# A change to a kernel

A Trainium2 kernel in raw Bass. Each change is traced through the code before it is run; then its result is given, and at the end why.

## The inputs

From the reference program:

~~~python
D_MODEL = 1024
BATCH = 1
SEQ = 1024
DEPTH = 1
DEC_BATCH = 1
DEC_SEQ = 32
PAST_LEN = 512
CHUNK = 64
HEAD_DIM = 64
FOX_HEADS = 8
SWA_HEADS = 8
SWA_KV_HEADS = 2
SWA_GROUP = SWA_HEADS // SWA_KV_HEADS
WINDOW = 128
WIN_CHUNKS = WINDOW // CHUNK
NUM_BUCKETS = 32
MAX_DISTANCE = 128
D_FF = 2816
CONV_W = 3
Q_BLOCK = 128
RMS_EPS = 1e-6
FORGET_BIAS_INIT = 3.0
FOX_W = FOX_HEADS * HEAD_DIM
SWA_W = SWA_HEADS * HEAD_DIM
SWA_KV_W = SWA_KV_HEADS * HEAD_DIM
IN_W = 3 * FOX_W + FOX_HEADS + SWA_W + 2 * SWA_KV_W + 2 * D_MODEL
SCALE = HEAD_DIM ** -0.5
kernel_name = 'hybrid_fox_swa_convffn_stream'
_drawn_inputs = setup_inputs
def setup_inputs(seed: int = 0) -> dict:
    key = jax.random.key(seed)
    ks = jax.random.split(key, 24)
    def nrm(k, shape, scale):
        return jax.random.normal(k, shape, jnp.float32) * scale
    return {
        'x_prompt': nrm(ks[0], (BATCH, SEQ, D_MODEL), 1.0),
        'x_sample': nrm(ks[1], (DEC_BATCH, DEC_SEQ, D_MODEL), 1.0),
        'cache_fox_k': nrm(ks[2], (DEPTH, DEC_BATCH, PAST_LEN, FOX_HEADS, HEAD_DIM), 1.0),
        'cache_fox_v': nrm(ks[3], (DEPTH, DEC_BATCH, PAST_LEN, FOX_HEADS, HEAD_DIM), 1.0),
        'cache_fox_logf': jax.nn.log_sigmoid(FORGET_BIAS_INIT + nrm(ks[4], (DEPTH, DEC_BATCH, PAST_LEN, FOX_HEADS), 1.0)),
        'cache_swa_k': nrm(ks[5], (DEPTH, DEC_BATCH, WINDOW, SWA_KV_HEADS, HEAD_DIM), 1.0),
        'cache_swa_v': nrm(ks[6], (DEPTH, DEC_BATCH, WINDOW, SWA_KV_HEADS, HEAD_DIM), 1.0),
        'state_ffn_conv': nrm(ks[7], (DEPTH, DEC_BATCH, CONV_W - 1, D_FF), 1.0),
        'rel_bias': nrm(ks[8], (NUM_BUCKETS, SWA_HEADS), 0.5),
        'norm_mix_pre': 1.0 + nrm(ks[9], (DEPTH, D_MODEL), 0.05),
        'norm_mix_post': 1.0 + nrm(ks[10], (DEPTH, D_MODEL), 0.05),
        'norm_ffn_pre': 1.0 + nrm(ks[11], (DEPTH, D_MODEL), 0.05),
        'norm_ffn_post': 1.0 + nrm(ks[12], (DEPTH, D_MODEL), 0.05),
        'w_in': nrm(ks[13], (DEPTH, D_MODEL, IN_W), D_MODEL ** -0.5),
        'fox_f_bias': FORGET_BIAS_INIT + nrm(ks[14], (DEPTH, FOX_HEADS), 0.5),
        'swa_sinks': nrm(ks[15], (DEPTH, SWA_HEADS), 0.5),
        'w_proj_fox': nrm(ks[16], (DEPTH, FOX_W, D_MODEL), FOX_W ** -0.5),
        'w_proj_swa': nrm(ks[17], (DEPTH, SWA_W, D_MODEL), SWA_W ** -0.5),
        'w_o': nrm(ks[18], (DEPTH, D_MODEL, D_MODEL), D_MODEL ** -0.5),
        'w_up': nrm(ks[19], (DEPTH, D_MODEL, 2 * D_FF), D_MODEL ** -0.5),
        'conv_w': nrm(ks[20], (DEPTH, CONV_W, D_FF), CONV_W ** -0.5),
        'conv_b': nrm(ks[21], (DEPTH, D_FF), 0.02),
        'w_down': nrm(ks[22], (DEPTH, D_FF, D_MODEL), D_FF ** -0.5),
    }
def setup_inputs(seed=0):
    import zlib
    import numpy as np
    out = dict(_drawn_inputs(seed))
    spreads = {}
    factors = {'swa_sinks': 8.0, 'conv_b': 4.812}
    for name, (base, spread) in spreads.items():
        noise = np.random.default_rng([zlib.crc32(name.encode()), seed]).standard_normal(out[name].shape)
        drawn = base * np.exp(spread * noise) if base else spread * noise
        out[name] = jnp.asarray(drawn.astype(out[name].dtype))
    for name, factor in factors.items():
        out[name] = (out[name] * factor).astype(out[name].dtype)
    return out
~~~

## The kernel

This version passes the check below. Parts that the changes do not touch are left out, as marked.

~~~python
import numpy as np
import concourse.bass as bass
from concourse import mybir
F32 = mybir.dt.float32
F32R = mybir.dt.float32r
ALU = mybir.AluOpType
ACT = mybir.ActivationFunctionType
AX = mybir.AxisListType
P = 128
D = 1024
KT = D // P
SEQ, DEC, PAST, WIN = 1024, 32, 512, 128
TOK = SEQ + DEC
NT = SEQ // P
# ... lines 15 to 19 left out
FT = FF // P
# ... lines 21 to 33 left out
SLABS = [("f", 0)]
# ... lines 35 to 49 left out
SLAB = {name: n for n, name in enumerate(SLABS)}
# ... lines 51 to 55 left out
S_WS, S_FFN = SLAB["ws", 0], len(SLABS)
NRAW, NSPL = 2, 3
HB = TOK // 2
CB = HB // 2
PLAIN = 3
PRODUCTS = ["P1", "P6", "P2", "P7", "P5", "P4", "P3"]
PLAIN_ORDER = [("u", 0, 0), ("u", 0, 1), ("v", 0, 0), ("v", 0, 1), ("u", 1, 0), ("v", 1, 0), ("u", 1, 1), ("v", 1, 1)]
# ... lines 63 to 69 stand in the diff
def split_tokens(c):
    return c * CH, (CH if c < 2 else CH2P), (0 if c < 2 else DEC)
def width(b, r):
    return SPAN * b + P * (r + 1)
def halves(b, r):
# ... lines 75 to 80 left out
def program(nc, x_prompt, x_sample, cache_fox_k, cache_fox_v, cache_fox_logf, cache_swa_k, cache_swa_v,
            state_ffn_conv, rel_bias, norm_mix_pre, norm_mix_post, norm_ffn_pre, norm_ffn_post, w_in,
            fox_f_bias, swa_sinks, w_proj_fox, w_proj_swa, w_o, w_up, conv_w, conv_b, w_down,
# ... lines 84 to 92 left out
    def place(name, shape, dt=F32, offset=None):
        size = 4 * int(np.prod(shape[1:]))
        o = at[0] if offset is None else offset
        if offset is None:
            at[0] += (size + 31) // 32 * 32
        return nc.alloc_sbuf_tensor_at(name, shape, dt, offset=o), o
# ... lines 99 to 108 left out
    raw, _ = place("raw", [P, NRAW, KT, P])
# ... lines 110 to 117 left out
    R3 = at[0]
    ot32, _ = place("ot32", [P, PAIRS, TOK], offset=R2)
    ktn, o2 = place("ktn", [P, TOK], offset=o_oth)
    vqn, o2 = place("vqn", [P, TOK], offset=o2 + 4 * TOK)
    rowsn, o2 = place("rowsn", [P, NT + 1, P], offset=o2 + 4 * TOK)
# ... lines 123 to 143 left out
    lsr, o2 = place("lsr", [HEADS, 5, TOK], offset=R3 + 16 * D)
    clt, o2 = place("clt", [HEADS, PAST], offset=o2 + 20 * TOK)
    assert o2 + 4 * PAST <= R3 + 44 * D
    cln, o2 = place("cln", [P, 4, HEADS], offset=R3 + 52 * D)
    cvn, o2 = place("cvn", [FT, 6, P], offset=o2 + 128)
    relb, o2 = place("relb", [32, HEADS], offset=o2 + 24 * P)
    oneh, o2 = place("oneh", [32, RELS], offset=o2 + 32)
    relt, o2 = place("relt", [HEADS, RELS], offset=o2 + 4 * RELS)
    ls0, o2 = place("ls0", [HEADS, TOK], offset=o2 + 4 * RELS)
    cum, o2 = place("cum", [HEADS, SEQ + SKEYS], offset=o2 + 4 * TOK)
# ... lines 154 to 157 left out
    fresh, o2 = place("fresh", [P, 512], offset=o_ssb)
    nsc, o2 = place("nsc", [P, 2, SKEYS], offset=o2 + 2048)
    qbd, o2 = place("qbd", [P, PAIRS, P], offset=o2 + 8 * SKEYS)
    ktc, o2 = place("ktc", [P, PAIRS, SKEYS], offset=o2 + 16 * P)
    pss, o2 = place("pss", [P, 2, SKEYS], offset=o2 + 16 * SKEYS)
    pts, o2 = place("pts", [P, 5, P], offset=o2 + 8 * SKEYS)
    assert o2 + 20 * P <= o_gst
    gm, o2 = place("gm", [P, 2, TOK], offset=o_ssb)
# ... lines 166 to 168 left out
    ptw_h, o2 = place("ptw_h", [P, 2, 512], F32R, offset=o_ssb + 32 * SPAN)
    ptw_l, o2 = place("ptw_l", [P, 2, 512], F32R, offset=o2 + 4096)
# ... lines 171 to 173 left out
    kwn, o2 = place("kwn", [P, 2, P], offset=o_oth + 8 * TOK)
    vwn, o2 = place("vwn", [P, 2, P], offset=o2 + 1024)
    kwt, o2 = place("kwt", [P, WKEYS], offset=o2 + 1024)
    bsw, o2 = place("bsw", [P, 2, WKEYS], offset=o2 + 4 * WKEYS)
    qg, o2 = place("qg", [P, P], offset=o2 + 8 * WKEYS)
    psw, o2 = place("psw", [P, 2, WKEYS], offset=o2 + 512)
    ptsw, o2 = place("ptsw", [P, 2, 2, P], offset=o2 + 8 * WKEYS)
    assert o2 + 16 * P <= R3
    m_h, _ = place("m_h", [P, KT, TOK], F32R, offset=R3)
    m_l, _ = place("m_l", [P, KT, TOK], F32R, offset=R3 + 4 * KT * TOK)
    wo = [place(f"wo{k}", [P, 2, D], F32R, offset=R1 + 8 * D * k)[0] for k in range(KT - 1)]
    o2 = R1 + 7 * 8 * D
# ... lines 186 to 188 left out
    assert o2 + 28 * CH <= R2 and CH <= 2 * SPAN
    wo_last_h, o2 = place("wo_last_h", [P, D], F32R, offset=R3 + 8 * KT * TOK)
    assert o2 + 4 * D <= nc.sbuf_usable_end
    wo_last_l = [place(f"wo_last_l{e}", [P, 512], F32R, offset=R1 + 7 * 8 * D + 2048 * e)[0] for e in range(2)]
    xt, o2 = place("xt", [P, 2, D], offset=R2)
    x1, o2 = place("x1", [P, 2, D], offset=o2 + 8 * D)
    h2n, o2 = place("h2n", [P, D], offset=o2 + 8 * D)
    junk2, o2 = place("junk2", [P, D], offset=o2 + 4 * D)
    g_post, o2 = place("g_post", [P, D], offset=o2 + 4 * D)
    g_ffn, o2 = place("g_ffn", [P, D], offset=o2 + 4 * D)
    assert o2 + 4 * D <= R3
    tb = []
    for i in range(3):
        o2 = R1 + 32 * HB * i
        tb.append((place(f"tb{i}_h", [P, 4, HB], F32R, offset=o2)[0], place(f"tb{i}_l", [P, 4, HB], F32R, offset=o2 + 16 * HB)[0],
                   place(f"tb{i}_f", [P, 4, HB], offset=o2 + 16 * HB)[0]))
    o_up = R1 + 96 * HB
    ws_h, o2 = place("ws_h", [P, 4, P], F32R, offset=o_up)
    ws_l, o2 = place("ws_l", [P, 4, P], F32R, offset=o2 + 2048)
    uext, o2 = place("uext", [P, 2, TOK + 4], offset=o2 + 2048)
    uv0, o2 = place("uv0", [P, TOK + GAP], offset=o2 + 8 * (TOK + 4))
    assert o2 + 4 * (TOK + GAP) <= R2
    uv1, o2 = place("uv1", [P, TOK + GAP], offset=R2)
    conv0, o2 = place("conv0", [P, TOK + GAP], offset=o2 + 4 * (TOK + 8))
    p1s, o2 = place("p1s", [P, HB], offset=o2 + 4 * (TOK + 8))
    u2s, o2 = place("u2s", [P, HB], offset=o2 + 4 * HB)
    u3s, o2 = place("u3s", [P, HB], offset=o2 + 4 * HB)
    t1f, o2 = place("t1f", [P, 4, HB], offset=o2 + 4 * HB)
    sw4, o_sw4 = place("sw4", [P, 4, 512], offset=o2 + 16 * HB)
    assert o_sw4 + 8192 <= R3
# ... lines 219 to 226 stand in the diff
        wd_h.append(ring_h[:, i].rearrange("p k c -> p (k c)") if i < NSPL else
                    place(f"wd{i}_h", [P, D], F32R, offset=o2)[0])
        wd_l.append(ring_l[:, i].rearrange("p k c -> p (k c)") if i < NSPL else
                    place(f"wd{i}_l", [P, D], F32R, offset=o2 + 4 * D)[0])
    yraw, o2 = place("yraw", [P, NY, 3 * P], offset=R1)
    yt_h, o2 = place("yt_h", [P, NY, 3 * P], F32R, offset=o2 + 12 * NY * P)
# ... lines 233 to 243 stand in the diff
    ident_in = sem("ident_in")
    gbc_in = sem("gbc_in")
    setup_in = sem("setup_in")
    raw_in = [sem(f"raw_in{i}") for i in range(NRAW)]
# ... lines 248 to 259 left out
    t_free = sem("t_free")
# ... lines 261 to 310 left out
    up_full = sem("up_full")
    up_act = sem("up_act")
    up_dve = sem("up_dve")
    w_high = sem("w_high")
    w_ready = sem("w_ready")
    sums_made = sem("sums_made")
    t_sum = [sem(f"t_sum{i}") for i in range(4)]
    t_hi = [sem(f"t_hi{i}") for i in range(4)]
    t_ready = [sem(f"t_ready{i}") for i in range(4)]
    y_done = sem("y_done")
    y_out = [sem("y_out0"), sem("y_out1")]
# ... lines 322 to 327 stand in the diff
    uext_zero = sem("uext_zero")
    down_full = sem("down_full")
    down_free = sem("down_free")
    fin_in = sem("fin_in")
    fin_sq = sem("fin_sq")
# ... lines 333 to 349 left out
        def link(self, ins):
            ins.then_inc(self.s, 1)
            self.v = self.v + 1
            self.eng.wait_ge(self.s, self.v)
# ... lines 354 to 369 left out
        return len(PLAIN_ORDER) * f + PLAIN_ORDER.index((kind_, t, c)) + 1
    def act_evicted(f, what, c):
        return len(PLAIN_ORDER) * PLAIN + 4 * (f - PLAIN) + dict(p1=0, c11=2)[what] + c + 1
    def dve_evicted(f, what, c):
        return 10 * (f - PLAIN) + 2 * ["u2", "u3", "c22", "c21", "c12"].index(what) + c + 1
# ... lines 375 to 381 stand in the diff
    def prompt_tiles(r):
        return [t for t in ROUNDS[r] if t < NT]
    def pieces(t, c):
        t0 = HB * t + CB * c
        if t0 + CB <= SEQ:
# ... lines 387 to 391 left out
    for n in range(S_FFN):
# ... lines 393 to 399 left out
    for n in range(S_FFN):
# ... lines 401 to 416 left out
        elif s in (-1, 3) or s > NU + 2:
# ... lines 418 to 458 left out
    SW_TI = [T_SWA + sum(sw_turns(i) for i in range(j)) + (j >= KW_STEP - 1) for j in range(len(SWU) + 1)]
    T_KW = SW_TI[KW_STEP - 1] - 1
    T_MIX = SW_TI[-1]
# ... lines 462 to 512 left out
    HALVES = 2 * (NT + 1)
# ... lines 514 to 518 left out
    with nc.Block() as block:
        def flat(slot):
            return slot.rearrange("p k c -> p (k c)")
        @block.sync
        def _(sp):
            def load(n, count_expr, dst, src):
                sp.wait_ge(slab_split, count_expr)
                sp.dma_start(dst, src).then_inc(raw_in[n % NRAW], 16)
            def slab_load(n):
                wait(sp, slab_split, n - NRAW + 1)
# ... lines 529 to 531 left out
                sp.dma_start(dst, src).then_inc(raw_in[n % NRAW], 16)
            for t in range(NT + 1):
                sp.dma_start(xin[0:rows(t), t, :], tok_rows(xp, xs, t)).then_inc(x_in[t], 16)
# ... lines 535 to 538 left out
            with nc.allow_non_contiguous_dma(reason="a few numbers"):
                sp.dma_start(smallf[0:HEADS, 0:1], fox_f_bias.rearrange("a h -> h a")).then_inc(forget_in, 16)
# ... lines 541 to 550 left out
            with nc.allow_non_contiguous_dma(reason="a few numbers"):
                for dst, src in loads:
                    sp.dma_start(dst, src).then_inc(setup_in, 16)
            assert SETUP == 16 * len(loads), len(loads)
            for n in range(3, S_FFN):
                slab_load(n)
            def up_load(f, j):
                n = S_FFN + 2 * f + j
                if f == 0:
                    sp.wait_ge(slab_split, n - NRAW + 1)
                elif f - 1 < PLAIN:
                    sp.wait_ge(slab_split, n - NRAW + 1)
                else:
# ... lines 564 to 576 stand in the diff
            def y_load(j):
                r, k = divmod(j, FT)
                s = j % NY
                if j < NY:
                    sp.wait_ge(up_full, product_done(FT - 1, "P7", 1))
                else:
                    sp.wait_ge(down_read, j - NY + 1)
                if r == 0:
                    sp.wait_ge(y_out[k % 2], 16 * (k // 2 + 1))
                t = prompt_tiles(r)
                sp.dma_start(yraw[:, s, 0:P * len(t)], d_y[k][:, P * t[0]:P * t[0] + P * len(t)]).then_inc(y_in[s], 16)
                if NT in ROUNDS[r]:
                    sp.dma_start(yraw[:, s, 2 * P:2 * P + DEC], d_y[k][:, SEQ + GAP:]).then_inc(y_in[s], 16)
            up_load(0, 0)
            up_load(0, 1)
            up_load(1, 0)
            up_load(1, 1)
            for f in range(FT):
                for j in range(2):
                    if f + 2 < FT:
# ... lines 597 to 608 stand in the diff
                down_load(j)
                if j == 10:
                    sp.wait_ge(up_full, UP_ALL)
                    sp.dma_start(g_fin[:, :], norm_ffn_post.to_broadcast([P, D])).then_inc(fin_in, 16)
                    for s in range(2):
                        sp.wait_ge(x1_out[s], 16 * (5 - s))
                    sp.dma_start(xlast[:, :], tok_rows(y_prompt[0], y_sample[0], NT - 1)).then_inc(x_last, 16)
            sp.wait_ge(misc_dve, MD_TAILS)
            for w in range(2):
                sp.dma_start(cv_p[0, 0, w].rearrange("(f r) -> f r", r=P), tlt[:, w, :]).then_inc(outs, 16)
                sp.dma_start(cv_s[0, 0, w].rearrange("(f r) -> f r", r=P), tlt[:, 2 + w, :]).then_inc(outs, 16)
            for e in range(2):
                cols_e = slice(512 * e, 512 * e + 512)
                sp.wait_ge(last_rows, e + 1)
                sp.dma_start(tok_rows(y_prompt[0], y_sample[0], NT - 1)[:, cols_e], acc[:, NT - 1, cols_e]).then_inc(outs, 16)
            sp.wait_ge(outs, 16 * 6)
            sp.wait_ge(outs_add, 16 * NT)
            sp.wait_ge(outs2, 64)
            sp.wait_ge(kv_out, 64 * (PAIRS + 1))
        def weight_block(f, name):
            n = S_FFN + 2 * f
            ru, rv = flat(raw[:, n % NRAW]), flat(raw[:, (n + 1) % NRAW])
# ... lines 631 to 640 left out
        def _(pool):
            order = Order(pool, pool_seq)
            order.link(nc.gpsimd.memset(zero, 0.0))
            order.link(nc.gpsimd.memset(power, -0.5))
            def split(src, high, low):
                order.link(nc.gpsimd.tensor_tensor(high, src, zero.to_broadcast(list(src.shape)), ALU.add))
                nc.gpsimd.tensor_tensor(low, src, high.bitcast(F32), ALU.subtract).then_inc(slab_split, 1)
# ... lines 648 to 664 left out
            for n in range(S_FFN):
                pool.wait_ge(raw_in[n % NRAW], 16 * (n // NRAW + 1))
                name, k = SLABS[n]
                if name != "wo":
                    if n >= NSPL:
                        pool.wait_ge(chunk_full, slab_end(S_WS if SLABS[n] == ("ws", 3) else n - NSPL))
                    if n == S_F:
                        high, src = ring_h[:, n, :, 0:FLOW], raw[:, n, :, 0:FLOW]
                        order.link(nc.gpsimd.tensor_tensor(high, src, zero.rearrange("p (k c) -> p k c", c=1)
                                                           .to_broadcast([P, KT, FLOW]), ALU.add))
                        nc.gpsimd.tensor_tensor(ring_h[:, n, :, FLOW:FLOW + HEADS], src[:, :, 0:HEADS],
                                                high[:, :, 0:HEADS].bitcast(F32), ALU.subtract).then_inc(slab_split, 1)
# ... lines 677 to 680 left out
                else:
                    pool.wait_ge(wo_high, k + 1)
                    if k == KT - 1:
                        for e in range(2):
                            pool.wait_ge(m_sum, 3 * KT - 3 + e)
                            cols_e = slice(512 * e, 512 * e + 512)
                            nc.gpsimd.tensor_tensor(wo_last_l[e][:, :], flat(raw[:, n % NRAW])[:, cols_e],
                                                    wo_last_h[:, cols_e].bitcast(F32), ALU.subtract
                                                    ).then_inc(slab_split if e else wo_half, 1)
                        continue
                    nc.gpsimd.tensor_tensor(wo[k][:, 1, :], flat(raw[:, n % NRAW]), wo[k][:, 0, :].bitcast(F32),
                                            ALU.subtract).then_inc(slab_split, 1)
            for t in range(NT + 1):
                mix_scales(t)
                if t % 2 and t // 2 < 2:
                    n = S_FFN + t // 2
                    pool.wait_ge(raw_in[n % NRAW], 16 * (n // NRAW + 1))
                    pool.wait_ge(chunk_full, CHUNKS)
                    ring_split(n)
            def plain_slabs(f):
                for j in range(2):
                    n = S_FFN + 2 * f + j
                    pool.wait_ge(raw_in[n % NRAW], 16 * (n // NRAW + 1))
                    if n - NSPL >= S_FFN:
                        g, i = divmod(n - NSPL - S_FFN, 2)
                        pool.wait_ge(up_full, plain_done(g, (6, 7)[i]))
# ... lines 707 to 718 stand in the diff
                    pool.wait_ge(raw_in[(n + i) % NRAW], 16 * ((n + i) // NRAW + 1))
                ru, rv = flat(raw[:, n % NRAW]), flat(raw[:, (n + 1) % NRAW])
                order.link(nc.gpsimd.tensor_tensor(sw4[:, 0, :], rv[:, 0:512], rv[:, 512:1024], ALU.add))
                order.link(nc.gpsimd.tensor_tensor(sw4[:, 1, :], sw4[:, 0, :], ru[:, 0:512], ALU.subtract))
                nc.gpsimd.tensor_tensor(sw4[:, 2, :], ru[:, 0:512], rv[:, 0:512], ALU.subtract)
                nc.gpsimd.tensor_tensor(sw4[:, 3, :], ru[:, 512:1024], sw4[:, 1, :], ALU.subtract).then_inc(sums_made, 1)
            def weight_lows(f):
                for i, name in enumerate(PRODUCTS):
                    pool.wait_ge(w_high, 7 * (f - PLAIN) + i + 1)
                    h, l, x = weight_block(f, name)
# ... lines 729 to 738 stand in the diff
            for f in range(PLAIN, FT):
                weight_sums(f)
                weight_lows(f)
            def add_rows(n):
                t = DOWN[n]
                pool.wait_ge(fin_norm, n + 1)
                pool.dma_start(tok_rows(y_prompt[0], y_sample[0], t), acc[0:rows(t), t, :], accum_op=ALU.add
# ... lines 746 to 749 left out
                pool.wait_ge(fin_eps, n + 1)
                nc.gpsimd.tensor_tensor(stat[0:r, 27 + t:28 + t], stat[0:r, 40 + t:41 + t], power[0:r, :], ALU.pow
                                        ).then_inc(scale_ready, 1)
            for s in range(2):
# ... lines 754 to 761 stand in the diff
                        final_scale(n)
                    if j == at_step + 4:
                        add_rows(n)
            for n in range(len(FINALS), NT + 1):
# ... lines 766 to 769 left out
        def _(pe):
# ... lines 771 to 778 left out
            def dense_chunk(n, c, k_tiles=KT, xh=ht_h, xl=ht_l, col=0, q=None):
                q = position(n, c) if q is None else q
# ... lines 781 to 783 left out
                wh = flat(ring_h[:, s]).rearrange("p (k c) -> p k c", k=k_tiles)
                wl = flat(ring_l[:, s]).rearrange("p (k c) -> p k c", k=k_tiles)
# ... lines 786 to 791 left out
            def transposes(blocks):
                b = tbank(ti[0])
                wait(pe, t_free, ti[0] - (3 if ti[0] < T_PRE else 1))
# ... lines 795 to 799 left out
            def dense_half(n, c, i):
                q = position(n, c)
                if i == 0:
                    pe.wait_ge(slab_split, n + 1)
                    pe.wait_ge(t_free, 6 * (c + 1))
# ... lines 805 to 810 left out
            def forget_dense(c):
                q = position(S_F, c)
                pe.wait_ge(slab_split, S_F + 1)
                pe.wait_ge(t_free, 6 * (c + 1))
# ... lines 815 to 834 left out
            pe.wait_ge(t_free, T_PRE)
# ... lines 836 to 873 left out
            def values(v):
# ... lines 875 to 878 left out
                pe.wait_ge(t_free, at_unit[2 * v + 1] + len(halves(b, 1)))
# ... lines 880 to 941 left out
            for g in range(2):
# ... lines 943 to 946 left out
                pe.wait_ge(t_free, T_SMP + 8 + 2 * g + 2)
# ... lines 948 to 983 left out
            def sw_values(j):
                g, qb = SWU[j]
                pe.wait_ge(t_free, SW_TI[j] + sw_turns(j))
# ... lines 987 to 1004 left out
            def sample_values():
                pe.wait_ge(t_free, SW_TI[SMP_J] + 2)
# ... lines 1007 to 1077 left out
            def plain_products(f):
                for i, (kind_, t, c) in enumerate(PLAIN_ORDER):
# ... lines 1080 to 1086 left out
                    if f == 0:
                        if i == 5:
                            mix_transposes(NT)
                        pe.wait_ge(t_free, T_MIX + (10 if t == 0 else 14 if c == 0 else HALVES))
# ... lines 1091 to 1098 left out
                    mm.then_inc(up_full, 1)
            def half_product(f, name, c, b, xh, xl, fresh_bank):
# ... lines 1101 to 1105 left out
                mm.then_inc(up_full, 1)
            def split_products(f):
# ... lines 1108 to 1111 left out
                if first:
                    pe.wait_ge(t_ready[2], 1)
# ... lines 1114 to 1122 left out
                if first:
                    pe.wait_ge(t_ready[3], 1)
# ... lines 1125 to 1127 left out
                if first:
                    pe.wait_ge(t_ready[1], 1)
# ... lines 1130 to 1135 left out
                if first:
                    pe.wait_ge(t_ready[0], 1)
# ... lines 1138 to 1170 left out
            for r in range(len(ROUNDS)):
                last = r == len(ROUNDS) - 1
                for q in range(FT + (LAG if last else 0)):
# ... lines 1174 to 1179 left out
                    for pos in range(3):
# ... lines 1181 to 1184 left out
                        if pos == 0:
                            pe.wait_ge(wd_ready, j + 1)
# ... lines 1187 to 1194 left out
        def _(act):
            order = Order(act, act_seq)
            cp = ACT.Copy
            def copy(out, in_, scale=1.0):
                return nc.scalar.activation(out, in_, cp, scale=scale)
            act.dma_start(gbc[:, :], norm_mix_pre.to_broadcast([P, D])).then_inc(gbc_in, 16)
# ... lines 1201 to 1212 left out
            def forget_lows(c):
                q = position(S_F, c)
                act.wait_ge(chunk_full, q + 1)
                copy(ls1[:, CH * c:CH * c + CH], bank[q % 3][FLOW:FLOW + HEADS, 0:CH]).then_inc(forget_low, 1)
# ... lines 1217 to 1235 left out
            def fold_low(v, w):
                act.wait_ge(pv_full, v + 1)
                wait(act, pv_free, v)
                copy(otmp[0:HD, 0:w], bank[7][HD:P, 0:w]).then_inc(pv_low, 1)
            def gate_store(i, c):
# ... lines 1241 to 1244 left out
                copy(gst[:, j % 2, :], bank[q % 3][:, 0:CH]).then_inc(freed_act, 1)
                act.wait_ge(freed_act, reads["act"][q + 1])
                act.dma_start(d_gate[i][:, CH * c:CH * c + CH], gst[:, j % 2, :]).then_inc(gate_out[j % 2], 16)
            def query_highs(n, c, q_out, h0, sample):
# ... lines 1249 to 1255 left out
                copy(q_out[HD:P, h0 + 1, t0:t0 + w], b[HD:P, 0:w], SCALE).then_inc(hi_done, 1)
# ... lines 1257 to 1283 left out
            def head_queries(p, h):
# ... lines 1285 to 1289 left out
                copy(qf[HD * h:HD * h + HD, h, :], q[HD * h:HD * h + HD, 0:SEQ], SCALE).then_inc(qhi, 1)
            def head_values(p, h):
                act.wait_ge(kv_rows, 2 * p + 2)
                wait(act, pv_full, (p - 1) * V_PAIR + V_PAIR // 2 * (h + 1))
                copy(vhl[:, :, h, 0:HD], rowsn[:, 0:NT, HD * h:HD * h + HD]).then_inc(vhi, 1)
            def out_high(i):
                act.wait_ge(pv_free, V_PAIR * (i + 1))
                copy(ot_h[:, i, 0:SEQ], ot32[:, i, 0:SEQ]).then_inc(ot_high, 1)
            def sw_out_high(i):
                act.wait_ge(pv_free, V_SW + (NT if i < 2 else len(SWU)))
                copy(ot_h[:, i, 0:SEQ], ot32[:, i, 0:SEQ]).then_inc(ot_high, 1)
# ... lines 1301 to 1433 left out
            for s in range(SW_STEPS):
                if s == NT - 1:
                    act.wait_ge(freed_dve, reads["dve"][slab_end(SLAB["sq", 3])])
                    copy(qs[:, PAIRS + 2, :], ktn[:, SEQ:TOK], SCALE)
                    copy(qs[:, PAIRS + 3, :], vqn[:, SEQ:TOK], SCALE).then_inc(hi_done, 1)
# ... lines 1439 to 1481 left out
            def merge_high(i):
                j, c = divmod(i, 3)
                act.wait_ge(m_sum, i + 1)
                copy(m_h[:, j, CH * c:CH * c + CH], merge_bank(i)[:, 0:CH]).then_inc(mh_done, 1)
            W_HIGHS = [1, 3, 5, 9, 12, 15, 18, 21]
            def out_weight_high(k):
                n = SLAB["wo", k]
                act.wait_ge(raw_in[n % NRAW], 16 * (n // NRAW + 1))
                high = wo_last_h[:, :] if k == KT - 1 else wo[k][:, 0, :]
                copy(high, flat(raw[:, n % NRAW])).then_inc(wo_high, 1)
# ... lines 1492 to 1511 left out
            act.dma_start(g_post[:, :], norm_mix_post.to_broadcast([P, D])).then_inc(g_in[0], 16)
            act.dma_start(xt[:, 0, :], tok_rows(xp, xs, 0)).then_inc(xt_in[0], 16)
            act.dma_start(g_ffn[:, :], norm_ffn_pre.to_broadcast([P, D])).then_inc(g_in[1], 16)
# ... lines 1515 to 1541 left out
            def plain_evict(f, i):
                kind_, t, c = PLAIN_ORDER[i]
                act.wait_ge(up_full, plain_done(f, i))
# ... lines 1545 to 1555 left out
            def weight_high(f, name):
                if name == "P1":
                    n = S_FFN + 2 * f
                    act.wait_ge(raw_in[n % NRAW], 16 * (n // NRAW + 1))
                if name == "P6":
                    act.wait_ge(sums_made, f - PLAIN + 1)
                if name == "P4":
                    n = S_FFN + 2 * f + 1
                    act.wait_ge(raw_in[n % NRAW], 16 * (n // NRAW + 1))
                if f > PLAIN:
                    act.wait_ge(up_full, product_done(f - 1, name, 1))
                else:
                    act.wait_ge(up_full, dict(P1=plain_done(PLAIN - 2, 7), P2=plain_done(PLAIN - 2, 7),
# ... lines 1569 to 1572 left out
                copy(h, x).then_inc(w_high, 1)
            def token_high(i):
                act.wait_ge(t_sum[i], 1)
                if i == 1:
                    act.wait_ge(up_full, plain_done(PLAIN - 1, 7))
                    copy(m_h[:, 0:4, HB:TOK], t1f[:, :, :]).then_inc(t_hi[i], 1)
                else:
                    g = {2: 0, 3: 1, 0: 2}[i]
                    copy(tb[g][0][:, :, :], tb[g][2][:, :, :]).then_inc(t_hi[i], 1)
            def p1_out(f, c):
                act.wait_ge(up_full, product_done(f, "P1", c))
                if f > PLAIN:
                    act.wait_ge(up_dve, dve_evicted(f - 1, "c21", c))
                copy(p1s[:, CB * c:CB * c + CB], bank[c][:, 0:CB]).then_inc(up_act, 1)
            def c11_out(f, c):
                act.wait_ge(up_full, product_done(f, "P2", c))
                if c == 0:
                    u_free(f)
                copy(uext[:, f % 2, GAP + CB * c:GAP + CB * c + CB], bank[c][:, 0:CB]).then_inc(up_act, 1)
            def y_high(j):
                s = j % NY
                r = j // FT
                act.wait_ge(y_in[s], y_landed(j))
                if j >= NY:
                    act.wait_ge(down_read, j - NY + 1)
                w = P * len(prompt_tiles(r))
                if NT in ROUNDS[r]:
# ... lines 1600 to 1607 stand in the diff
                    act.wait_ge(up_full, product_done(FT - 1, "P2", 1))
                elif j == 3:
                    act.wait_ge(w_ready, blocks_made(FT - 1, "P3"))
                elif j < 6:
# ... lines 1612 to 1618 stand in the diff
                for i in range(len(PLAIN_ORDER)):
                    plain_evict(f, i)
                    if f == 0 and i == 4:
                        mix_high(NT)
                    if f == 1 and i == 1:
# ... lines 1624 to 1664 left out
            act.wait_ge(up_full, UP_ALL)
            def final_square(n):
# ... lines 1667 to 1670 left out
                if t == NT:
                    copy(junk3[0:DEC, :], acc[DEC:2 * DEC, NT, :]).then_inc(fin_fold, 1)
# ... lines 1673 to 1697 left out
        def _(dve):
            order = Order(dve, dve_seq)
# ... lines 1700 to 1704 left out
            def lows(i, outs):
                dve.wait_ge(t_high, HIGHS[i + 1])
                o, b, h = outs(tbank(i))
                V.tensor_tensor(o, b, h.bitcast(F32), ALU.subtract).then_inc(t_free, 1)
# ... lines 1709 to 1717 left out
            def forget_chunk(c):
# ... lines 1719 to 1721 left out
                V.scalar_tensor_tensor(ls0[:, CH * c:CH * c + CH], bank[q % 3][0:HEADS, 0:CH], smallf[0:HEADS, 0:1],
                                       ls1[:, CH * c:CH * c + CH], ALU.add, ALU.add).then_inc(freed_dve, 1)
# ... lines 1724 to 1747 left out
            V.tensor_scalar(lsr[:, 2, :], lsr[:, 1, :], 1.0, None, ALU.add).then_inc(misc_dve, 1)
# ... lines 1749 to 1771 left out
            V.tensor_tensor_scan(cum[:, SEQ + PAST:], ones[:, 0:DEC], lsr[:, 0, SEQ:TOK],
                                 cum[:, SEQ + PAST - 1:SEQ + PAST], ALU.mult, ALU.subtract).then_inc(misc_dve, 1)
# ... lines 1774 to 1784 left out
            def stage_rows(dst, i0):
                for i, (t, m) in enumerate(((0, 4), (4, 4), (8, 1))):
                    dve.wait_ge(t_full, i0 + i + 1)
                    r = rows(t)
                    V.tensor_copy(dst[0:r, t:t + m, :],
                                  tbank(i0 + i)[0:r, 0:P * m].rearrange("p (t c) -> p t c", c=P)).then_inc(t_free, 1)
                dve.wait_ge(t_free, i0 + 3)
# ... lines 1792 to 1804 left out
            def head_query_lows(p, h):
# ... lines 1806 to 1809 left out
                V.scalar_tensor_tensor(qf[lo_rows, h, :], q[hi_rows, 0:SEQ], SCALE, qf[hi_rows, h, :].bitcast(F32),
                                       ALU.mult, ALU.subtract).then_inc(kq_ready, 1)
            def head_value_lows(p, h):
                f = 2 * p + h
                dve.wait_ge(vhi, f + 1)
                V.tensor_tensor(vhl[:, :, h, HD:P], rowsn[:, 0:NT, HD * h:HD * h + HD],
                                vhl[:, :, h, 0:HD].bitcast(F32), ALU.subtract).then_inc(v_ready, 1)
# ... lines 1817 to 1831 left out
            for p in range(PAIRS):
                for s in range(NU + 4 if p == LAST else NU):
# ... lines 1834 to 1867 left out
                    if g >= 4 and g % 2 == 0:
# ... lines 1869 to 1873 left out
                        V.tensor_tensor(ot32[a:a + HD, pv, SPAN * b:SPAN * b + SPAN], bank[7][0:HD, 0:SPAN],
                                        otmp[0:HD, 0:SPAN], ALU.add).then_inc(pv_free, 1)
# ... lines 1876 to 1905 left out
            for i in range(8):
                dve.wait_ge(t_full, T_SMP + i + 1)
                o, w = (0, PAST) if i % 2 == 0 else (PAST, DEC)
                V.tensor_copy(ktc[:, i // 2, o:o + w], tbank(T_SMP + i)[:, 0:w]).then_inc(t_free, 1)
            dve.wait_ge(t_free, T_SMP + 8)
# ... lines 1911 to 1934 left out
            for g in range(2):
# ... lines 1936 to 1941 left out
                V.tensor_copy(pts[:, 0:4, :], tbank(i)[:, :].rearrange("p (k c) -> p k c", c=P)).then_inc(t_free, 1)
                dve.wait_ge(t_full, i + 2)
                V.tensor_copy(pts[0:DEC, 4, :], tbank(i + 1)[0:DEC, 0:P]).then_inc(t_free, 1)
# ... lines 1945 to 1973 left out
            def sw_maxima(j):
# ... lines 1975 to 1992 left out
                V.tensor_tensor(att[:, 16 + a:20 + a], smallf[:, 8 + 4 * g:12 + 4 * g], att[:, 44:48],
                                ALU.subtract).then_inc(mx_ready, 1)
# ... lines 1995 to 2025 left out
            def sample_queries():
                dve.wait_ge(t_full, T_KW + 1)
                V.tensor_copy(kwt[:, :], tbank(T_KW)[:, 0:WKEYS]).then_inc(t_free, 1)
# ... lines 2029 to 2036 left out
            def sample_maxima():
# ... lines 2038 to 2048 left out
                V.tensor_tensor(att[:, 6:8], smallf[:, 16:18], att[:, 0:2], ALU.subtract).then_inc(mx_ready, 1)
# ... lines 2050 to 2057 left out
            def sample_probabilities():
                for g in range(2):
# ... lines 2060 to 2062 left out
                    V.tensor_copy(ptsw[0:DEC, g, 1, :], tbank(i)[0:DEC, P:2 * P]).then_inc(t_free, 1)
# ... lines 2064 to 2116 left out
            for i in range(3 * KT):
# ... lines 2118 to 2127 left out
                V.tensor_tensor(b, b, fox2[i % 4][:, :], ALU.add).then_inc(m_sum, 1)
# ... lines 2129 to 2137 left out
            for t in range(NT + 1):
                r = rows(t)
                dve.wait_ge(mix_sq, 3 * t + 2)
                V.tensor_tensor(stat[0:r, 2:3], stat[0:r, 0:1], stat[0:r, 1:2], ALU.add).then_inc(mix_mean, 1)
# ... lines 2142 to 2149 left out
                V.tensor_tensor(x1[0:r, t % 2, :], x1[0:r, t % 2, :], xt[0:r, t % 2, :], ALU.add).then_inc(x1_ready, 1)
# ... lines 2151 to 2161 left out
            dve.wait_ge(up_full, 1)
# ... lines 2163 to 2166 left out
            def conv_taps(f, taps):
                x, o = uext[:, f % 2], conv[f % 2]
                W2 = TOK + GAP
                if 0 in taps:
# ... lines 2171 to 2175 left out
                    link(V.tensor_scalar(o[:, :], x[:, 0:W2], cwt[:, 0, f:f + 1], cwt[:, 3, f:f + 1], ALU.mult, ALU.add))
                for w in (1, 2):
                    if w in taps:
                        link(V.scalar_tensor_tensor(o[:, :], x[:, w:w + W2], cwt[:, w, f:f + 1], o[:, :], ALU.mult, ALU.add))
# ... lines 2180 to 2188 left out
            def first_tokens():
                link(V.tensor_tensor(t1f[:, :, :], m_h[:, 0:4, HB:TOK].bitcast(F32), m_h[:, 0:4, 0:HB].bitcast(F32),
                                     ALU.subtract))
                link(V.tensor_tensor(t1f[:, :, :], t1f[:, :, :], m_l[:, 0:4, HB:TOK].bitcast(F32), ALU.add))
                V.tensor_tensor(t1f[:, :, :], t1f[:, :, :], m_l[:, 0:4, 0:HB].bitcast(F32), ALU.subtract
                                ).then_inc(t_sum[1], 1)
                dve.wait_ge(t_sum[1], 1)
                t2 = tb[0][2][:, :, :]
                link(V.tensor_tensor(t2, m_h[:, 4:8, HB:TOK].bitcast(F32), t1f[:, :, :], ALU.subtract))
                V.tensor_tensor(t2, t2, m_l[:, 4:8, HB:TOK].bitcast(F32), ALU.add).then_inc(t_sum[2], 1)
            def last_tokens():
                t4 = tb[2][2][:, :, :]
# ... lines 2201 to 2206 stand in the diff
                    V.tensor_tensor(m_l[:, 0:4, HB:TOK], t1f[:, :, :], m_h[:, 0:4, HB:TOK].bitcast(F32), ALU.subtract
                                    ).then_inc(t_ready[i], 1)
                else:
                    g = {2: 0, 3: 1, 0: 2}[i]
                    V.tensor_tensor(tb[g][1][:, :, :], tb[g][2][:, :, :], tb[g][0][:, :, :].bitcast(F32), ALU.subtract
                                    ).then_inc(t_ready[i], 1)
            def u_sum(f, what, c):
                dve.wait_ge(up_full, product_done(f, dict(u2="P6", u3="P7")[what], c))
# ... lines 2215 to 2218 left out
                V.tensor_tensor((u2s if what == "u2" else u3s)[:, sl], bank[2 + c][:, 0:CB], p1s[:, sl], ALU.add
                                ).then_inc(up_dve, 1)
            def out_sum(f, what, c):
                name, b, x, t = dict(c22=("P5", 4, u3s, 1), c21=("P4", 2, p1s, 0), c12=("P3", 4, u2s, 1))[what]
                dve.wait_ge(up_full, product_done(f, name, c))
# ... lines 2224 to 2226 left out
                for o, i, w in pieces(t, c):
                    dst = uext[:, f % 2, GAP + o:GAP + o + w] if what == "c12" else uv[f % 2][:, o:o + w]
                    ins = V.tensor_tensor(dst, bank[b + c][:, i:i + w], x[:, CB * c + i:CB * c + i + w], ALU.add)
                ins.then_inc(up_dve, 1)
            def y_low(j):
                s = j % NY
# ... lines 2233 to 2235 left out
                if NT in ROUNDS[r]:
                    V.tensor_tensor(ysm[:, s, DEC:2 * DEC], yraw[:, s, 2 * P:2 * P + DEC], ysm[:, s, 0:DEC].bitcast(F32),
                                    ALU.subtract)
                V.tensor_tensor(yt_l[:, s, 0:w], yraw[:, s, 0:w], yt_h[:, s, 0:w].bitcast(F32), ALU.subtract
                                ).then_inc(yt_ready, 1)
            first_tokens()
            last_tokens()
# ... lines 2243 to 2248 stand in the diff
            gated(1)
            for f in range(PLAIN, FT):
                conv_taps(f - 1, (0, 1))
                u_sum(f, "u2", 0)
                u_sum(f, "u2", 1)
# ... lines 2254 to 2269 left out
            def down_out(n):
                t = DOWN[n]
                r = down_rows(t)
                for e in range(2):
                    i = 2 * n + e
                    dve.wait_ge(down_full, i + 1)
                    V.tensor_copy(acc[0:r, t, 512 * e:512 * e + 512], bank[(6 + i) % 8][0:r, :]).then_inc(down_free, 1)
            def final_rows(n):
# ... lines 2278 to 2280 left out
                V.scalar_tensor_tensor(acc[0:r, t, :], acc[0:r, t, :], stat[0:r, 27 + t:28 + t], g_fin[0:r, :],
                                       ALU.mult, ALU.mult).then_inc(fin_norm, 1)
            def fold():
                dve.wait_ge(fin_fold, 1)
                V.tensor_tensor(acc[0:DEC, NT, :], acc[0:DEC, NT, :], junk3[0:DEC, :], ALU.add).then_inc(fin_folded, 1)
            for j in range(4, N_STEPS):
                y_low(j)
# ... lines 2288 to 2294 stand in the diff
                    for n in range(3 * r, 3 * r + 3):
                        down_out(n)
                    if r == 0:
                        dve.wait_ge(fin_in, 16)
# ... lines 2299 to 2310 left out
            for e in range(2):
                half = acc[:, t, 512 * e:512 * e + 512]
                link(V.scalar_tensor_tensor(half, half, stat[:, 27 + t:28 + t], g_fin[:, 512 * e:512 * e + 512],
                                            ALU.mult, ALU.mult))
                V.tensor_tensor(half, half, xlast[:, 512 * e:512 * e + 512], ALU.add).then_inc(last_rows, 1)
# ... lines 2316 to 2352 left out
~~~

## The check

Each version is built for the chip and then run in the instruction-level simulator with its race detector on. The run must end, and the outputs must be finite and agree with the reference within bounds. A version can fail by a data race, a semaphore race, a deadlock, NaN or inf, wrong values, a read of memory that it has not written, or a refusal by the build. The simulator fills memory that was never written with NaN and refuses most reads of bytes that still belong to an earlier tile.

## Change 1, to the kernel above

~~~diff
--- before.py
+++ after.py
@@ -63,7 +63,7 @@
 GAP = 2
 ROUNDS = [[NT, 0, 1], [2, 3, 4], [5, 6, 7]]
 LAG = 2
-NW, NY = 8, 6
+NW, NY, NWR = 8, 6, 4
 assert CB % 2 == 0 and HB < SEQ < HB + CB + CB
 assert S_FFN % NSPL == 0
 CONST_W = P + 2 * SPAN + DEC
@@ -219,8 +219,8 @@
     conv1, o2 = place("conv1", [P, TOK + GAP], offset=R3 + 8 * KT * TOK)
     assert o2 + 4 * (TOK + GAP) <= nc.sbuf_usable_end
     uv, conv = [uv0, uv1], [conv0, conv1]
-    acc, o2 = place("acc", [P, NT + 1, D], offset=o_up)
-    assert o2 + 4 * D * (NT + 1) <= o_sw4
+    acc, o2 = place("acc", [P, NT + 1, D], offset=R3 + 30 * D)
+    assert o2 + 4 * D * (NT + 1) <= R3 + 8 * KT * TOK
     wd_h, wd_l = [], []
     for i in range(NW):
         o2 = [o_sw4, R1 + 64 * HB, R1 + 64 * HB + 8 * D, R3, R3 + 8 * D][i - NSPL]
@@ -233,11 +233,13 @@
     yt_l, o2 = place("yt_l", [P, NY, 3 * P], F32R, offset=o2 + 12 * NY * P)
     ysm, o2 = place("ysm", [P, NY, 2 * DEC], F32R, offset=o2 + 12 * NY * P)
     assert o2 + 8 * NY * DEC <= R1 + 64 * HB
-    g_fin, o2 = place("g_fin", [P, D], offset=R3 + 4 * KT * TOK)
+    g_fin, o2 = place("g_fin", [P, D], offset=R3 + 16 * D)
     junk3, o2 = place("junk3", [P, D], offset=o2 + 4 * D)
     tlt, o2 = place("tlt", [FT, 4, P], offset=o2 + 4 * D)
     xlast, o2 = place("xlast", [P, D], offset=o2 + 16 * P)
-    assert o2 + 4 * D <= R3 + 8 * KT * TOK
+    assert o2 + 4 * D <= R3 + 4 * KT * TOK
+    wraw = [raw[:, i].rearrange("p k c -> p (k c)") for i in range(NRAW)]
+    wraw += [t1f.ap().rearrange("p k c -> p (k c)")[:, D * i:D * i + D] for i in range(2)]
     bank = [nc.alloc_psum_tensor(f"bank{i}", [P, 512], F32) for i in range(8)]
     ident = cst[:, 0:P]
     sem = nc.alloc_semaphore
@@ -322,6 +324,7 @@
     y_in = [sem(f"y_in{i}") for i in range(NY)]
     yt_high = sem("yt_high")
     yt_ready = sem("yt_ready")
+    wd_in = [sem(f"wd_in{i}") for i in range(NWR)]
     wd_high = sem("wd_high")
     wd_ready = sem("wd_ready")
     down_read = sem("down_read")
@@ -375,7 +378,6 @@
     def blocks_made(f, name):
         return 7 * (f - PLAIN) + PRODUCTS.index(name) + 1
     N_STEPS = FT * len(ROUNDS)
-    N_DOWN = S_FFN + 2 * FT
     def y_landed(j):
         s = j % NY
         return sum(32 if NT in ROUNDS[i // FT] else 16 for i in range(s, j + 1, NY))
@@ -564,13 +566,14 @@
                     sp.wait_ge(w_ready, blocks_made(f - 1, ("P2", "P4")[j]))
                 sp.dma_start(raw[:, n % NRAW], cols(wup, j * FF + f * P)).then_inc(raw_in[n % NRAW], 16)
             def down_load(j):
-                n = N_DOWN + j
                 if j < NRAW:
                     sp.wait_ge(w_ready, blocks_made(FT - 1, ("P2", "P4")[j]))
+                elif j < NWR:
+                    sp.wait_ge(t_ready[1], 1)
                 else:
-                    sp.wait_ge(wd_ready, j - NRAW + 1)
+                    sp.wait_ge(wd_ready, j - NWR + 1)
                 k = j % FT
-                sp.dma_start(flat(raw[:, n % NRAW]), w_down[0][P * k:P * k + P, :]).then_inc(raw_in[n % NRAW], 16)
+                sp.dma_start(wraw[j % NWR], w_down[0][P * k:P * k + P, :]).then_inc(wd_in[j % NWR], 16)
             def y_store(f):
                 sp.wait_ge(y_done, f + 1)
                 sp.dma_start(d_y[f], conv[f % 2][:, :]).then_inc(y_out[f % 2], 16)
@@ -597,12 +600,11 @@
                         up_load(f + 2, j)
                     elif f + 2 == FT:
                         down_load(j)
+                        down_load(j + NRAW)
                     if j == 0 and f >= 1:
                         y_store(f - 1)
             for j in range(4):
                 y_load(j)
-            for j in range(2, 4):
-                down_load(j)
             y_store(FT - 1)
             for j in range(4, N_STEPS):
                 y_load(j)
@@ -707,12 +709,6 @@
                     else:
                         pool.wait_ge(chunk_full, CHUNKS)
                     ring_split(n)
-            def token_sum():
-                t3 = tb[1][2][:, :, :]
-                for o, a, b, op in ((t3, m_h[:, 4:8, HB:TOK], m_h[:, 0:4, HB:TOK], ALU.subtract),
-                                    (t3, t3, m_l[:, 4:8, HB:TOK], ALU.add)):
-                    order.link(nc.gpsimd.tensor_tensor(o, a if a is t3 else a.bitcast(F32), b.bitcast(F32), op))
-                nc.gpsimd.tensor_tensor(t3, t3, m_l[:, 0:4, HB:TOK].bitcast(F32), ALU.subtract).then_inc(t_sum[3], 1)
             def weight_sums(f):
                 n = S_FFN + 2 * f
                 for i in range(2):
@@ -729,10 +725,6 @@
                     nc.gpsimd.tensor_tensor(l, x, h.bitcast(F32), ALU.subtract).then_inc(w_ready, 1)
             for f in range(1, PLAIN):
                 plain_slabs(f)
-                if f == 1:
-                    pool.wait_ge(t_free, T_MIX + HALVES)
-                    pool.wait_ge(up_full, 1)
-                    token_sum()
             pool.wait_ge(h_rows, H_PRE + NT + 1)
             pool.wait_ge(mix_sq, 3 * (NT + 1))
             pool.wait_ge(uext_zero, 1)
@@ -754,8 +746,7 @@
                 pool.wait_ge(x1_out[s], 16 * (5 - s))
             for j in range(N_STEPS):
                 pool.wait_ge(wd_high, j + 1)
-                n = N_DOWN + j
-                nc.gpsimd.tensor_tensor(wd_l[j % NW][:, :], flat(raw[:, n % NRAW]), wd_h[j % NW][:, :].bitcast(F32),
+                nc.gpsimd.tensor_tensor(wd_l[j % NW][:, :], wraw[j % NWR], wd_h[j % NW][:, :].bitcast(F32),
                                         ALU.subtract).then_inc(wd_ready, 1)
                 for n, at_step in FINALS.items():
                     if j == at_step + 1:
@@ -1600,8 +1591,7 @@
                     copy(ysm[:, s, 0:DEC], yraw[:, s, 2 * P:2 * P + DEC])
                 copy(yt_h[:, s, 0:w], yraw[:, s, 0:w]).then_inc(yt_high, 1)
             def down_high(j):
-                n = N_DOWN + j
-                act.wait_ge(raw_in[n % NRAW], 16 * (n // NRAW + 1))
+                act.wait_ge(wd_in[j % NWR], 16 * (j // NWR + 1))
                 if j >= NW:
                     act.wait_ge(down_read, j - NW + 1)
                 elif j == 0:
@@ -1612,7 +1602,7 @@
                     act.wait_ge(up_full, product_done(FT - 1, "P4", 1))
                 else:
                     act.wait_ge(up_full, UP_ALL)
-                copy(wd_h[j % NW][:, :], flat(raw[:, n % NRAW])).then_inc(wd_high, 1)
+                copy(wd_h[j % NW][:, :], wraw[j % NWR]).then_inc(wd_high, 1)
             for s in range(2):
                 act.wait_ge(x1_out[s], 16 * (5 - s))
             for f in range(PLAIN):
@@ -2201,6 +2191,11 @@
                 dve.wait_ge(t_sum[2], 1)
                 link(V.tensor_tensor(t4, m_h[:, 4:8, 0:HB].bitcast(F32), tb[0][2][:, :, :], ALU.subtract))
                 V.tensor_tensor(t4, t4, m_l[:, 4:8, 0:HB].bitcast(F32), ALU.add).then_inc(t_sum[0], 1)
+            def other_tokens():
+                t3 = tb[1][2][:, :, :]
+                link(V.tensor_tensor(t3, m_h[:, 4:8, HB:TOK].bitcast(F32), m_h[:, 0:4, HB:TOK].bitcast(F32), ALU.subtract))
+                link(V.tensor_tensor(t3, t3, m_l[:, 4:8, HB:TOK].bitcast(F32), ALU.add))
+                V.tensor_tensor(t3, t3, m_l[:, 0:4, HB:TOK].bitcast(F32), ALU.subtract).then_inc(t_sum[3], 1)
             def token_low(i):
                 dve.wait_ge(t_hi[i], 1)
                 if i == 1:
@@ -2243,6 +2238,7 @@
             conv_taps(0, (0, 1, 2))
             token_low(2)
             token_low(0)
+            other_tokens()
             gated(0)
             conv_taps(1, (0, 1, 2))
             token_low(3)
@@ -2288,7 +2284,7 @@
                 if j == 14:
                     dve.wait_ge(misc_pe, MP_TAILS)
                     V.tensor_copy(tlt[:, :, :], bank[5][0:FT, :].rearrange("p (k c) -> p k c", c=P)).then_inc(misc_dve, 1)
-                if j in (FT + 3, 2 * FT + 3):
+                if j in (FT + 1, 2 * FT + 1):
                     r = j // FT - 1
                     for s in range(2):
                         dve.wait_ge(y_out[s], 16 * (FT // 2))
~~~

### Trace

1. Hunks in order.
 - Constants: `NWR = 4` is new.
 - `acc` moves from `o_up` to `R3 + 30 * D`.
 - `g_fin`, `junk3`, `tlt`, `xlast` move to `R3 + 16 * D` onward; `wraw` is two `raw` slots plus two slices of `t1f`.
 - Semaphores `wd_in[0..3]` are new; `N_DOWN` goes.
 - `down_load` writes `wraw[j % NWR]`, with new waits and increments.
 - Sync loop: `down_load(j + NRAW)` is issued at f = 20; the later loads of 2 and 3 go.
 - Pool: `token_sum` goes, with waits on `t_free` and `up_full`.
 - Pool low split and ACT `down_high` read `wraw`.
 - DVE gains `other_tokens`, called after `token_low(0)`.
 - DVE `down_out` moves from FT + 3 to FT + 1.

2. Space. With TOK = 1056, D = 1024 and KT = 8, `m_h` covers R3 to R3+33D and `m_l` covers 33D to 66D. The `wd` slots 6 and 7 use 0 to 16D, `g_fin` 16D to 20D, `junk3` 20D to 24D, `tlt` (2048 bytes) 24D to 26D, `xlast` 26D to 30D. `acc` is 9·4096 = 36D, from 30D to exactly 66D, so `<= R3 + 8 * KT * TOK` holds with equality. The `conv1` buffer starts at 66D and is not touched.

3. Do the new tenants of `m_h` and `m_l` arrive while up products still read them? `g_fin` and `xlast` follow `sp.wait_ge(up_full, UP_ALL)`. `final_square` follows `act.wait_ge(up_full, UP_ALL)`. `down_out` waits `down_full`, produced by down matmuls issued on TensorE after the up products; the Trainium skill's TensorE page says matmuls start and complete in program order. `tlt` is written at j = 14, after `y_low(14)`, whose load waited `down_read` 9. That means down matmuls had already run, so these places are ordered.

4. `t1f` as staging. It holds 4·528 = 2112 floats per partition; slices 0..1024 and 1024..2048 fit. Its last reader is `token_low(1)`: `V.tensor_tensor(m_l[:, 0:4, HB:TOK], t1f..., ...).then_inc(t_ready[i], 1)`. That instruction follows `dve.wait_ge(t_hi[i], 1)`, so ACT's read is finished too. `sp.wait_ge(t_ready[1], 1)` therefore closes slots 2 and 3 at their first load.

5. Reuse of the slots. Load 4 waits `wd_ready` 1, load 5 waits 2, load 65 waits 62. Each Pool low split waits `wd_high`, so both readers are done. `wd_in[j % 4]` is expected at 16·(j // 4 + 1): load 0 gives 16, load 4 gives 32, load 65 on slot 1 gives 272. Only one load per semaphore is in flight. The count is consistent.

6. First loads of slots 0 and 1. The old target was `raw[:, n % NRAW]` with n = S_FFN + 2·FT + j; the new one is `raw[:, j]`. Are these the same slot? That depends on the parity of `S_FFN = len(SLABS)`. Lines 35 to 49, which fill `SLABS`, are left out, but the weights fix the count. In `w_in` there are 1 forget slab, 12 fox q/k/v, 4 sliding q (`SLAB["sq", 3]`), 2 sliding k/v and 16 gate slabs of 128 columns, which is 35. The projections add 4 and 4 (`("ws", 3)` is the last of one), and `wo` adds KT = 8. The total is 51, and `assert S_FFN % NSPL == 0` accepts 51 = 3·17. So S_FFN is odd.

7. Slots for f = 21. The u slab is n = 51 + 42 = 93, in `raw[1]`; the v slab is n = 94, in `raw[0]`. `weight_block` says the same: `ru, rv = flat(raw[:, n % NRAW]), flat(raw[:, (n + 1) % NRAW])`. Formerly load 0 had n = 95, `raw[1]`, the u slot, after the P2 wait. Now load 0 goes to `raw[0]`, the v slot.

8. Does `w_ready, blocks_made(FT - 1, "P2")` cover the readers of v? `PRODUCTS` is P1, P6, P2, P7, P5, P4, P3, so the wait is 7·18 + 3 = 129. P4 is block 132. `weight_high` for "P4" waits for slab n = S_FFN + 2·f + 1, the v slab, so it reads `rv`. `up_load` confirms the pairing: j = 0 (u) is freed by P2, j = 1 (v) by P4. The body of `weight_block` is partly left out, yet these two waits leave no other reading of which slab P4 takes.

9. Schedule at f = 20, j = 0. Sync passes at w_ready 129 and starts `sp.dma_start(wraw[0], ...)` into `raw[0]`. ACT still has `copy(h, x)` for P4 of f = 21, held by `product_done(20, "P4", 1)`, and Pool then has `tensor_tensor(l, x, h.bitcast(F32), ALU.subtract)` on the same bytes. No semaphore orders this DMA after either read: the DMA waits only for 129, and the readers make 132 without waiting on `wd_in`. It is a write against unordered reads. If the data lands first, P4's weights become `w_down` rows and values go wrong as well. Load 1 goes to `raw[1]` after P4, which is later than u needs.

10. Removed `token_sum` and new `other_tokens`. The sum reads `m_h` and `m_l`, which `first_tokens` already read on DVE; its steps are linked, and `tb[1]` is written after `dve.wait_ge(up_full, 1)`. ACT's call order for `token_high` sits in left-out lines: if 3 precedes 2 or 0 there, DVE's `token_low` would wait on ACT while ACT waits on `t_sum[3]`. The printed lines do not decide this.

11. `down_out` at j = 23. `y_low(23)` runs first, so the steps through 23 are available to TensorE. `LAG = 2` lengthens only the last round (`range(FT + (LAG if last else 0))`), so round 0 ends at step 21, before 23. No cycle is seen, though lines 1174 to 1194 are left out.

12. Forecast. The riskiest access is load 0 into `raw[0]` under the P2 wait, unordered on every schedule with P4's two reads of the v slab. A race report comes ahead of the wrong values it may cause; the unseen `token_high` order is only a possible deadlock. The remaining doubt is the count of 51, inferred from the weights and the printed assert.

Verdict before the run: it fails with a data race (chance of passing: 9 in 100).

### Result

The version failed with a data race.

~~~text
RaceCondition: Single-core race (core 0)
READ(raw_58) without proper synchronization with prior op WRITE(raw_58) that updates wd_in0 to 16, but this READ only waited on wd_in0 >= 0. The prior op is SDMA packets on HWDGE queue of SP (qSPDynamicHW) engines 0,1,2,3,4,5,6,7,8,9,10,11,12,13,14,15 (#139 on engine 0).
Prior Instruction I-437 :  SP DMACopy wait:S[w_ready]>=129 out=[dt.float32@raw_58_set:[[2048, 128], [1, 1024]]] in=[dt.float32@in_w_down_set:[[1024, 128], [1, 1024]]] queue=qSPDynamicHW mode=Copy oob_is_err=True cce_op=AluOpType.bypass single_packet=False ant_dge_precooked=True  update:S[wd_in0]+=16
Current Instruction I-15536 : ACT Activation wait:S[up_full]>=274 out=[dt.float32r@ring_h_59_set+1536:[[3072, 128], [1, 512]]] in=[dt.float32@raw_58_set+512:[[2048, 128], [1, 512]], 0, 1, 0] func=ActivationFunctionType.Copy  update:S[w_high]++1
~~~

## Trying a fix

Steps 7 to 9 found it: I-437 is load 0 into `raw[0]` after `w_ready` 129, and I-15536, behind `up_full` 274, is P4's high copy of the last feature. `wraw` set it off. A repair must give load 0 the u slot, whose existing P2 wait suffices.

~~~diff
--- before.py
+++ after.py
@@ -239,5 +239,5 @@
     xlast, o2 = place("xlast", [P, D], offset=o2 + 16 * P)
     assert o2 + 4 * D <= R3 + 4 * KT * TOK
-    wraw = [raw[:, i].rearrange("p k c -> p (k c)") for i in range(NRAW)]
+    wraw = [raw[:, (S_FFN + i) % NRAW].rearrange("p k c -> p (k c)") for i in range(NRAW)]
     wraw += [t1f.ap().rearrange("p k c -> p (k c)")[:, D * i:D * i + D] for i in range(2)]
     bank = [nc.alloc_psum_tensor(f"bank{i}", [P, 512], F32) for i in range(8)]
~~~

With `S_FFN` odd, load 0 goes to `raw[1]` after P2 and load 1 to `raw[0]` after P4, the pairing `up_load` uses. ACT and Pool read through the same list, so they follow, and no count or space total changes. The remaining risk is what the first race hid: the unprinted `token_high` order against `other_tokens`, and `down_out` at FT + 1 against unprinted final steps. It looks likely to hold. Chance of passing: 82 in 100.

The patched version passed the check.

The run confirms that the reported race is gone, and the check found no second fault behind it; the version was not run on a chip. The patch cures the fault and gives up nothing of the change: staging in `t1f`, the moved `acc` and `down_out` at FT + 1 stay. Making load 0 wait for P4's block instead would also order it, so the u slot was not the only repair, but load 0 would then wait for block 132 instead of 129. The forecast's view of `token_high` was a guess at left-out lines; the passing run shows no deadlock there.

## Why change 1 failed

The rule comes from the code: a load into a slot may start only after a wait that covers the last readers of that same slot. Before the change the running index kept load and wait paired: with `N_DOWN` odd, load 0 fell on the u slot, freed by P2, and load 1 on the v slot, freed by P4.

A chip could be harmed too (not run). The Trainium skill's overview page says engines run independently and unsynchronised access is a real hazard. P4 could take `w_down` rows as weights.

The trace in hindsight. Steps 6 to 9 decided it, and they hold. Recounted: 7·18 + 3 = 129, 126 + 6 = 132, slot 1's last count 16·17 = 272, load 65's wait 65 − 4 + 1 = 62, `acc` 30D + 36D = 66D.

Step 6 inferred 51 from the slab widths, with the filling lines left out; the message's slot settles the parity, though not the count itself. Step 8 rested on a partly omitted `weight_block`; the address `+512` in `raw_58` agrees with it.

Step 10's possible deadlock over `token_high` and step 11's `down_out` at j = 23 stand unchanged in the patched version, which passed the check, so neither is a fault there.

To carry over. When a ring's slot index loses its running offset, as `raw[:, n % NRAW]` became `raw[:, i]`, compute the offset modulo the number of slots (here its parity) and check that each wait kept from the old code still covers the last readers of the slot now written.
